# A change to a kernel

A Trainium2 kernel in Tile. Each change is traced through the code before it is run; then its result is given, and at the end why.

## The inputs

From the reference program:

~~~python
D_MODEL = 1024
BATCH = 1
SEQ = 512
DEPTH = 2
GRID_W = 64
CTX_LEN = 256
N_MIXERS = 4
EPS = 1e-6
ROPE_THETA = 10000.0
Q_BLOCK = 128
NEG_INF = -1e30
MLA_HEADS = 16
MLA_NOPE = 64
MLA_ROPE = 32
MLA_QK = MLA_NOPE + MLA_ROPE
MLA_V = 64
MLA_Q_LORA = 384
MLA_KV_LORA = 256
S5_GROUP = 16
S5_GROUPS = D_MODEL // S5_GROUP
S5_STATE = 64
S5_DT_MIN = 1e-3
S5_DT_MAX = 1e-1
NA_HEADS = 16
NA_HEAD_DIM = D_MODEL // NA_HEADS
NA_WIN_H = 8
NA_WIN_W = 16
GQA_HEADS = 8
GQA_KV_HEADS = 2
GQA_HEAD_DIM = D_MODEL // GQA_HEADS
FFN_HIDDEN = -(-(8 * D_MODEL) // (3 * 256)) * 256
kernel_name = 'hybrid_interleaved_mla_s5_natten_gqa_dit'
~~~

The reference program's inputs, by name, type and shape:

~~~text
x: float32 [1, 512, 1024]
c: float32 [1, 1024]
ctx: float32 [1, 256, 1024]
c_ctx: float32 [1024]
ada_w: float32 [2, 1024, 6144]
ada_b: float32 [2, 6144]
norm_mix: float32 [2, 1024]
norm_ffn: float32 [2, 1024]
ffn_w_in: float32 [2, 1024, 5632]
ffn_w_out: float32 [2, 2816, 1024]
mla_w_in: float32 [1, 1024, 672]
mla_g_q: float32 [1, 384]
mla_g_kv: float32 [1, 256]
mla_w_uq: float32 [1, 384, 1536]
mla_w_ukv: float32 [1, 256, 2048]
mla_g_qn: float32 [1, 96]
mla_g_kn: float32 [1, 96]
mla_w_o: float32 [1, 1024, 1024]
s5_a_re: float32 [1, 2, 64, 64]
s5_a_im: float32 [1, 2, 64, 64]
s5_log_dt: float32 [1, 2, 64]
s5_b_re: float32 [1, 2, 64, 64, 16]
s5_b_im: float32 [1, 2, 64, 64, 16]
s5_c_re: float32 [1, 2, 64, 16, 64]
s5_c_im: float32 [1, 2, 64, 16, 64]
s5_d: float32 [1, 1024]
s5_w_glu: float32 [1, 1024, 2048]
na_w_qkv: float32 [0, 1024, 3072]
na_g_qn: float32 [0, 64]
na_g_kn: float32 [0, 64]
na_rpb: float32 [0, 16, 15, 31]
na_w_o: float32 [0, 1024, 1024]
gqa_w_qkv: float32 [0, 1024, 1536]
gqa_g_qn: float32 [0, 128]
gqa_g_kn: float32 [0, 128]
gqa_w_o: float32 [0, 1024, 1024]
~~~

## The kernel

This version passes the check below. Parts that the changes do not touch are left out, as marked.

~~~python
import math
from contextlib import ExitStack
import numpy as np
import concourse.bass as bass
import concourse.tile as tile
from concourse import mybir
from concourse._compat import with_exitstack
F32 = mybir.dt.float32
F32R = mybir.dt.float32r
AF = mybir.ActivationFunctionType
ALU = mybir.AluOpType
AX = mybir.AxisListType
PSUM = bass.MemoryType.PSUM
P = 128
D = 1024
KT = D // P
NL = 512
NC = 256
T = NL + NC
NT = T // P
# ... lines 21 to 30 stand in the diff
NOPE = 64
ROPE = 32
QK = NOPE + ROPE
DV = 64
QL = 384
KVL = 256
HT = 22
HBLK = [(0, 8), (8, 15), (15, 22)]
CONSTS = [("cc", 2 * KT), ("ident", P), ("gnorm", 4 * KT), ("ada_b", 96), ("gqk", 2), ("grope", 4 * ROPE),
          ("s5_d", KT), ("i16", 16)]
@with_exitstack
def trunk_kernel(ctx: ExitStack, tc: tile.TileContext, ins: dict, outs: dict):
    nc = tc.nc
    const = ctx.enter_context(tc.tile_pool(name="const", bufs=1, reuse_waits="tile"))
    wst = ctx.enter_context(tc.tile_pool(name="wst", bufs=1, reuse_waits="tile"))
    def pool(name, **kw):
        return tc.tile_pool(name=name, bufs=1, reuse_waits="tile", **kw)
    banks = ExitStack()
    cur = {}
    def use_banks(name, two, one):
        banks.close()
        cur["pool"] = banks.enter_context(tc.tile_pool(name=name, bufs=1, space=PSUM, reuse_waits="tile"))
        cur["n"] = (two, one)
    def ps2(name):
        return cur["pool"].tile([P, 1024], F32, tag="s2", name=name, bufs=cur["n"][0])
    def ps1(name):
        return cur["pool"].tile([P, 512], F32, tag="s1", name=name, bufs=cur["n"][1])
    use_banks("psum_z", 3, 2)
    def split_by(eng, hi, lo, src, pin=False):
        ins_ = nc.scalar.activation(hi, src, AF.Copy)
        if pin:
            tc.keep_in_program_order(ins_)
        eng.tensor_tensor(lo, src, hi.bitcast(F32), ALU.subtract)
    def split(hi, lo, src, pin=False):
        split_by(nc.vector, hi, lo, src, pin)
    more = {"pool": None}
    def load(src, cols, name, extra=False):
        pool_, tag = (more["pool"], "x") if extra and more["pool"] else (wst, "w")
        raw = pool_.tile([P, cols], F32, tag=f"{tag}_raw", name=f"wr_{name}", bufs=2)
        nc.sync.dma_start(raw, src)
        return raw, cols, name, pool_, tag
    def halve(w):
        raw, cols, name, pool_, tag = w
        hi = pool_.tile([P, cols], F32R, tag=f"{tag}_hi", name=f"wh_{name}", bufs=2)
        lo = pool_.tile([P, cols], F32R, tag=f"{tag}_lo", name=f"wl_{name}", bufs=2)
        split(hi, lo, raw, stream.pinned)
        return hi, lo
    def weight(src, cols, name):
        return halve(load(src, cols, name))
    class Stream:
        def __init__(self, specs):
            self.specs = iter(specs)
            self.loaded, self.split = [], []
            self.held = self.pinned = False
        def ahead(self, depth):
            while len(self.loaded) < depth and not self.held:
                spec = next(self.specs, None)
                if spec is None:
                    self.held = True
                    break
                self.loaded.append(load(*spec))
        def take(self):
            depth = 4 if more["pool"] else 2
            while len(self.split) < depth:
                self.ahead(depth)
                if not self.loaded:
                    break
                self.split.append(halve(self.loaded.pop(0)))
            self.ahead(depth)
            return self.split.pop(0)
# ... lines 101 to 104 left out
    for name_, n_ in CONSTS:
        views[name_] = packed[:, at : at + n_]
        at += n_
# ... lines 108 to 138 left out
    def ada_finish(layer, q, m4, acc=None):
# ... lines 140 to 147 left out
        to, b = (two(m[:, 0:16]), two(b[:, 0:16])) if mixed else (pairs(z[:, 4 * q : 4 * q + 4]) for z in (m, b))
        nc.vector.tensor_tensor(to, got, b.to_broadcast([P, 2, 2, 2]), op=ALU.add)
        if mixed or q in (2, 3) or layer == 0 and q in (8, 9):
            w_, a = (0, 8) if q < 4 else (1, 32)
            k = slice(2 * q, 2 * q + 2) if mixed else slice(4 * q - a, 4 * q - a + 4)
# ... lines 153 to 156 left out
    def ada_m4(layer, q, pool_=None):
        return (pool_ or pm).tile([P, P], F32, tag="ada_m", name=f"adam_{layer}_{q}", bufs=2)
    def ada_step(layer, q, r, w, m4):
        acc = ps1(f"ada_{layer}_{q}_{r}")
        ada_products(acc, w, r, True, True)
        if r == 0:
            nc.scalar.activation(m4, acc[:, 0:P], AF.Copy)
# ... lines 164 to 167 left out
    def ada_rest(pool_):
# ... lines 169 to 180 left out
        for j, (layer, q, h) in enumerate(todo):
# ... lines 182 to 187 left out
            if h == 0:
                m4 = ada_m4(layer, q, pool_)
                nc.scalar.activation(m4, acc[:, 0:P], AF.Copy)
# ... lines 191 to 197 left out
            yield
        ada_finish(*due)
        yield
    def ada_rows(pool_, f0, f1, n_):
        cb = pool_.tile([P, D], F32, tag="ada_c", name=f"ada_c{f0}")
        nc.sync.dma_start(cb, ins["cl"].broadcast_to([P, D]))
        nc.scalar.activation(cb, cb, AF.Silu)
        ws = {}
        def fetch(f):
            if f < f1:
                ws[f] = pool_.tile([P, D], F32, tag="ada_t", name=f"adat_{f}", bufs=n_)
                nc.sync.dma_start(ws[f], ins["ada_t"][f - 24])
        for f in range(f0, f0 + n_):
            fetch(f)
        yield
        for a in range(f0, f1, n_):
            for f in range(a, min(a + n_, f1)):
                w = ws.pop(f)
                tc.keep_in_program_order(nc.vector.scalar_tensor_tensor(
                    w, w, 1.0, cb, op0=ALU.mult, op1=ALU.mult, accum_out=mods[1][:, f, 0:1]))
                fetch(f + n_)
            if a + n_ < f1:
                yield
        m = mods[1][:, f0:f1, 0:1]
        nc.vector.tensor_add(m, m, ada_b[:, 1, f0:f1].unsqueeze(2))
        if f0 == 24:
            a = amods[3][:, :, 0:1]
            nc.vector.tensor_scalar_add(a, mods[1][:, 32:40, 0:1], 1.0)
            nc.vector.tensor_mul(a, a, gnorm[:, 3].unsqueeze(2))
        yield
# ... lines 228 to 250 left out
    class Norm:
# ... lines 252 to 265 left out
        def bcast(self):
# ... lines 267 to 275 left out
            bc = (ps2 if self.n > 512 else ps1)(f"bc{name}")
            dg = self.square(f"dg{name}")
            for i in range(nt):
                d = dg[:, i * P : (i + 1) * P]
                nc.vector.tensor_scalar(d, ident, r[:, i : i + 1], None, op0=ALU.mult)
                self.end = nc.tensor.matmul(bc[:, i * P : (i + 1) * P], ones, d, start=True, stop=True)
            return bc
    def modulate(part, which, shift, hh, hl, bc, tiles):
        v, a, b = part
        for k in range(KT):
            t = tiles[k % len(tiles)](f"hm{which}_{a}_{k}", b - a)
            nc.vector.tensor_mul(t, x[:, k, a:b], bc[:, : b - a])
# ... lines 288 to 311 left out
    with pool("pa") as pa:
# ... lines 313 to 320 left out
        def quad(q):
            acc = ps1(f"ada_0_{q}")
            for r in range(4):
                t = (4 * q + r) % 5
                w = (raw_tile(("w_raw", "w_hi", "w_lo")[t], f"adaw_0_{q}_{r}") if t < 3 else
                     pa.tile([P, 1024], F32, tag="ada", name=f"adaw_0_{q}_{r}", bufs=4))
# ... lines 327 to 329 left out
            nc.scalar.activation(m4, acc[:, 0:P], AF.Copy)
# ... lines 331 to 339 left out
        def x_norm(ci):
            x = xs[ci]
            bc = ps1(f"bc0_{ci}")
# ... lines 343 to 347 left out
            for i in range(2):
                for h in range(2):
                    nc.tensor.matmul(bc[:, 256 + i : 257 + i], sa[:, h, i * P : (i + 1) * P], ones[:, 0:1],
                                     start=(h == 0), stop=(h == 1))
            r = pa.tile([P, 2], F32, tag="rs", name=f"rs0_{ci}", bufs=2)
            nc.vector.tensor_scalar(r, bc[:, 256:258], 1.0 / D, EPS, op0=ALU.mult, op1=ALU.add)
            pow_mhalf(r, r)
            for i in range(2):
                dg = pa.tile([P, P], F32, tag="dg", name=f"dg0_{ci}_{i}", bufs=2)
                nc.vector.tensor_scalar(dg, ident, r[:, i : i + 1], None, op0=ALU.mult)
                nc.tensor.matmul(bc[:, i * P : (i + 1) * P], ones, dg, start=True, stop=True)
            nc.vector.tensor_mul(x, x, bc[:, 0:CH].unsqueeze(1).to_broadcast([P, KT, CH]))
# ... lines 360 to 371 left out
        def z_products(i, z, ks):
            hh, hl = halves[i // 2]
            sl = slice((i % 2) * P, (i % 2 + 1) * P)
# ... lines 375 to 408 left out
        def z_turn(i, zn):
            sl = slice(i * P, (i + 1) * P)
# ... lines 411 to 417 left out
        for i in range(NT):
# ... lines 419 to 437 left out
            if i == NT - 2:
                w0s = [weight(ins["mla_w_ukv"][0], 2 * 512, "ukv0"), weight(ins["mla_w_uq"][0][:, :768], 768, "uq0_0")]
                uq_raw = load(ins["mla_w_uq"][0][:, 768:], 384, "uq0_768")[0]
# ... lines 441 to 447 left out
    with pool("pc") as pc:
        class Group:
# ... lines 450 to 467 left out
            def keys(self, i):
# ... lines 469 to 472 left out
                sl = slice(i * P, (i + 1) * P)
# ... lines 474 to 478 left out
                nc.scalar.activation(kvs, kv.rearrange("p (h d) -> p h d", h=4), AF.Copy)
                ss = self.rstd(kvs[:, :, :NOPE], NOPE, f"k{g}_{i}", kss[:, i : i + 1], 1.0)
                hi = self.v[:, i, :, 0, :]
                nc.scalar.activation(hi, kvs[:, :, NOPE:], AF.Copy)
                nc.gpsimd.tensor_tensor(self.v[:, i, :, 1, :], kvs[:, :, NOPE:], hi.bitcast(F32), ALU.subtract)
                for j in range(2):
                    hs = slice(2 * j, 2 * j + 2)
# ... lines 486 to 491 left out
            def queries(self, i):
# ... lines 493 to 496 left out
                sl = slice(i * P, (i + 1) * P)
                q = ps1(f"q{g}_{i}")[:, :384]
                for k in range(3):
                    qwh, qwl = self.wq[k // 2]
                    ws = slice(384 * (k % 2), 384 * (k % 2) + 384)
# ... lines 502 to 504 left out
                nc.scalar.activation(qs, q.rearrange("p (h d) -> p h d", h=4), AF.Copy)
# ... lines 506 to 520 left out
                for j in range(2):
                    hs = slice(2 * j, 2 * j + 2)
# ... lines 523 to 528 left out
            def normalise(self):
                g, st = self.g, {}
                def start():
                    rec = pr.tile([P, NT, 4], F32, tag="rec", name=f"rec{g}")
                    st["r"] = pr.tile([P, NT, 8], F32, tag="rhl", name=f"rhl{g}")
                    for i in (slice(0, 4), slice(4, NT)):
                        nc.vector.reciprocal(rec[:, i], self.rsum[:, i])
                        split(st["r"][:, i, 0:4].bitcast(F32R), st["r"][:, i, 4:8], rec[:, i])
                def turn(c):
# ... lines 538 to 541 left out
                    nc.scalar.activation(st[c], rt[:8, : 2 * P], AF.Copy)
                def scale(c):
                    bc = ps1(f"rb{g}_{c}").rearrange("p (j t) -> p j t", j=2)
                    for j in range(2):
                        nc.tensor.matmul(bc[:, j], hselr[:, j, :], st[c], start=True, stop=True)
                    o = of[:, 2 * g : 2 * g + 2, 2 * c * P : 2 * (c + 1) * P]
                    nc.vector.tensor_mul(o, o, bc)
                return [start] + [lambda c=c, f=f: f(c) for c in range(3) for f in (turn, scale)]
        class Head:
# ... lines 551 to 553 left out
            def turn(self, j, halves=(0, 1)):
# ... lines 555 to 557 left out
                hi, lo = self.t[j]
                g = gqk[:, j : j + 1]
                for c in halves:
# ... lines 561 to 563 left out
                    cs = slice(384 * c, 384 * c + 384)
                    nc.scalar.activation(hi[:, cs], tp, AF.Copy, scale=g)
                    nc.vector.scalar_tensor_tensor(lo[:, cs], tp, g, hi[:, cs].bitcast(F32),
                                                   op0=ALU.mult, op1=ALU.subtract)
            def scores(self, i):
# ... lines 569 to 571 left out
                sl = slice(i * P, (i + 1) * P)
# ... lines 573 to 585 left out
            def turn_p(self, i, p):
                nkt = NT if i < 4 else 2
                n_ = i % 4
                if n_ == 0:
# ... lines 590 to 592 left out
                for c in range(0, nkt, 3):
# ... lines 594 to 598 left out
                    dh = self.ph[:, c : c + m, n_ * P : (n_ + 1) * P]
                    dl = self.pl[:, c : c + m, n_ * P : (n_ + 1) * P]
                    nc.scalar.activation(dh, pt3, AF.Copy)
                    nc.vector.tensor_sub(dl, pt3, dh.bitcast(F32))
                return (lambda ph=self.ph, pl=self.pl: self.values(i == 5, ph, pl)) if i in (3, 5) else None
            def values(self, isc, ph, pl):
# ... lines 605 to 612 left out
                nc.scalar.activation(o, oo[64:128, :], AF.Copy)
# ... lines 614 to 619 left out
        ada = ada_tasks(0, range(4, QUADS), lambda name: raw_tile("w_raw", name))
        for i, t in enumerate(proj[: NT + 3]):
            t()
            if i in EARLY:
                ada.pop(0)()
            if i == NT:
                head.turn(1)
        head.turn(0, (0,))
        bg0 = proj[NT + 3 :] + [lambda h=head: h.turn(0, (1,))]
# ... lines 629 to 638 left out
        for g in range(4):
            nxt = Group(g + 1) if g < 3 else None
            proj = nxt.tasks() if nxt else []
            for hd in range(4):
                following = Head(grp, hd + 1) if hd < 3 else (Head(nxt, 0) if nxt else None)
                turns = [lambda j=j: following.turn(j) for j in range(2)] if following else []
# ... lines 645 to 653 left out
                if len(ada) > left + 1:
                    bg.insert(1, ada.pop(0))
                if len(ada) > left:
                    bg.append(ada.pop(0))
# ... lines 658 to 670 left out
            advance(0)
        last = prev.normalise()
        for i in (0, 1, 3):
            last[i]()
        while product:
            advance(0)
    mla.close()
    use_banks("psum_b", 3, 2)
    px = ctx.enter_context(pool("px"))
    x = px.tile([P, KT, T], F32, tag="x", name="x")
    nc.scalar.dma_start(x[:, :, :NL], ins["xT"])
    nc.scalar.dma_start(x[:, :, NL:], ins["cT"])
    def residual(acc, part, m, gate):
        v, a, b = part
        nc.vector.scalar_tensor_tensor(x[:, m, a:b], acc, gate[:, m, v : v + 1], x[:, m, a:b],
                                       op0=ALU.mult, op1=ALU.add)
    def accs_for(parts, name, n=1):
        if len(parts) == 1:
            ts = [ps2(f"{name}_{j}") for j in range(0, n, 2)]
            w = parts[0][2] - parts[0][1]
            return [[ts[j // 2][:, 512 * (j % 2) : 512 * (j % 2) + w]] for j in range(n)]
        ts = [ps2(f"{name}_{j}") for j in range(n)]
        return [[t[:, 512 * i : 512 * i + b - a] for i, (_, a, b) in enumerate(parts)] for t in ts]
    def passes(accs, w, ops, i, k, first, last):
        wh, wl = (z[:, i * P : (i + 1) * P] for z in w)
        for st, lo, s, e in ((wh, 0, first, False), (wh, 1, False, False), (wl, 0, False, last)):
            for acc, xs in zip(accs, ops):
                nc.tensor.matmul(acc, st, xs[lo][:, k, :], start=s, stop=e)
    def linear(accs, w, ops, n=KT):
        for k in range(n):
            passes(accs, w, ops, k, k, k == 0, k == n - 1)
    def part_of(t, part):
        return t[:, :, part[1] : part[2]]
    BLOCKS = ([(0, 5), (5, 10), (10, 14), (14, 18), (18, 22)], [(0, 8), (8, 15), (15, 22)])
    def ffn_specs(layer):
        for bi, (b0, b1) in enumerate(BLOCKS[layer]):
            for ht in range(b0, b1):
                for j in range(2):
                    yield ins["ffn_w_in"][layer, ht, j], KT * P, f"wi{layer}_{ht}_{j}", layer * j > 0
            for m in range(KT):
                yield (ins["ffn_w_out"][layer, m, :, b0:b1, :].rearrange("p a b -> p (a b)"), (b1 - b0) * P,
                       f"wo{layer}_{bi}_{m}", layer * m % 2 > 0)
    def specs():
        for p_ in range(2):
            for m in range(KT):
                yield ins["mla_w_o"][m], KT * P, f"wmo{p_}_{m}", m % 2 == 0 and p_ + m > 0
        yield from ffn_specs(0)
        yield None
        for p_ in range(2):
            for m in range(1, KT):
                for j in range(2):
                    yield ins["s5_w_glu"][m, j], KT * P, f"wg{p_}_{m}_{j}", m * j > 0
        yield from ffn_specs(1)
    stream.specs = iter(specs())
    def ffn(layer, parts, pf, first, ops, hooks, norm=None, ahead=None):
        blocks = BLOCKS[layer]
        n = parts[-1][2]
        ub = max(b - a for a, b in blocks)
        gate = mod(layer, 5)
        for bi, (b0, b1) in enumerate(blocks):
            uh = pf.tile([P, ub, n], F32R, tag="uh", name=f"uh{layer}_{bi}")
            ul = pf.tile([P, ub, n], F32R, tag="ul", name=f"ul{layer}_{bi}")
            uops = [(part_of(uh, p_), part_of(ul, p_)) for p_ in parts]
            for ht in range(b0, b1):
                if ht == 0:
                    firsts = first()
                if ht < len(firsts):
                    ab = firsts[ht]
                else:
# ... lines 740 to 745 stand in the diff
                    nc.scalar.activation(sa[:, a:b], acc, AF.Silu)
                    nc.vector.tensor_mul(u[:, a:b], accb, sa[:, a:b])
                split(uh[:, ht - b0, :], ul[:, ht - b0, :], u)
                next(hooks, None)
            for m in range(KT):
                w = stream.take()
                acc, = accs_for(parts, f"fo{layer}_{bi}_{m}")
# ... lines 753 to 759 stand in the diff
                    if m == 3:
                        ahead()
                if layer and b1 == HT:
                    nc.sync.dma_start(outs["out"][:, m, :], x[:, m, :NL])
    def begin(ab, ws, i, ops, ks=range(KT)):
        for k in ks:
            for acc, w in zip(ab, ws):
                passes([acc[i]], w, [ops], k, k, k == 0, k == KT - 1)
    with pool("pd") as pd:
        def pair(name, part, tags):
            return [pd.tile([P, KT, part[2] - part[1]], F32R, tag=f"{t}{part[0]}", name=f"{name}{t}{part[0]}") for t in tags]
        o_ops = [pair("o", p_, ("hh", "hl")) for p_ in PARTS]
        def o_split(i, ks):
            for k in ks:
                split(o_ops[i][0][:, k], o_ops[i][1][:, k], of[:, k, PARTS[i][1] : PARTS[i][2]])
        o_split(0, range(6))
        last[2]()
        last[4]()
        o_split(0, (6, 7))
        last[5]()
        last[6]()
        o_split(1, range(KT))
        right.close()
        ops = []
        with pool("wx") as wx:
            tiles = [lambda nm, n, p_=p_: p_.tile([P, T], F32, tag="sq", name=nm, bufs=2)[:, :n] for p_ in (pd, wx)]
            more["pool"] = wx
            for p_, op in zip(PARTS, o_ops):
                norm = Norm(wx if p_[0] else pd, p_[2] - p_[1], f"1_{p_[0]}", None if p_[0] else T, "sqc" if p_[0] else "sq")
                early = {}
                if p_[0] == 0:
                    for m in range(3):
                        early[m] = accs_for([p_], f"mo{p_[0]}_{m}")[0], stream.take()
                        for k in range(6):
                            passes(*early[m], [op], k, k, k == 0, False)
                for m in range(KT):
                    if m in early:
                        acc, w = early[m]
                        for k in (6, 7):
                            passes(acc, w, [op], k, k, False, k == 7)
                    else:
                        acc, = accs_for([p_], f"mo{p_[0]}_{m}")
                        linear(acc, stream.take(), [op])
                    residual(acc[0], p_, m, mod(0, 2))
                    norm.add(m, x[:, m, p_[1] : p_[2]])
                if p_[0]:
                    f0 = accs_for(PARTS, "f0_0", 2), [stream.take() for _ in range(2)]
                    begin(*f0, 0, ops[0], range(5))
                hp = pair("h", p_, ("hh", "hl"))
                bc = norm.bcast()
                modulate(p_, 1, mod(0, 3), *hp, bc, tiles)
                ops.append(hp)
            norm1 = norm
            more["pool"] = None
        with pool("pf0") as pf:
            def first():
                ab, ws = f0
                with tc.issue_after(norm1.end.ins):
                    begin(ab, ws, 0, ops[0], range(5, KT))
                begin(ab, ws, 1, ops[1])
                return [ab]
            pp = right.enter_context(pool("pp", side="right"))
            def hooks0():
# ... lines 823 to 831 stand in the diff
                pq_ = right.enter_context(pool("ps5w", side="right"))
                mix["pool"] = pq_
                mix["params"] = s5_params(nc, pq_, sp)
# ... lines 835 to 841 stand in the diff
                    raw = load(ins["s5_w_glu"][0, j], KT * P, f"wg0_0_{j}")[0]
# ... lines 843 to 849 stand in the diff
                for a, v, c in chunk_columns(x[:, 0, :]):
                    nc.vector.tensor_scalar(hw[:, :, c], a, amods[2][:, 0, v : v + 1], None, op0=ALU.mult)
                mix["ht"] = ps2("s5ht0")
                for t in range(8):
                    nc.tensor.transpose(mix["ht"][:, t * P : (t + 1) * P], hw[:, t, :], ident)
                group = pq_.tile([P, 8], F32, tag="s0g", name="s0g")
                nc.vector.tensor_reduce(group, ident.rearrange("p (g c) -> p g c", c=16), AX.X, ALU.add)
                sg = pq_.tile([P, KT, 8, 2], F32, tag="s0s", name="s0s")
                for v in range(2):
                    nc.vector.tensor_tensor(sg[:, :, :, v], group.unsqueeze(1).to_broadcast([P, KT, 8]),
                                            mod(1, 0)[:, :, v : v + 1].to_broadcast([P, KT, 8]), ALU.mult)
                sel = pq_.tile([P, 16, 8], F32, tag="s0e", name="s0e")
                nc.vector.tensor_copy(sel, views["i16"].unsqueeze(2).to_broadcast([P, 16, 8]))
                sp_ = ps1("s0p")
                nc.tensor.matmul(sp_[:, 0 : 16 * KT], sel.rearrange("p c s -> p (c s)"),
                                 sg.rearrange("p k g v -> p (k g v)"), start=True, stop=True)
                mix["shift"] = pq_.tile([P, KT, 8, 2], F32, tag="s0t", name="s0t")
                nc.vector.tensor_copy(mix["shift"].rearrange("p k g v -> p (k g v)"), sp_[:, 0 : 16 * KT])
            def chunk_roots(norm):
                ss = ps1("ss2")
                for j, src in enumerate(norm.apart):
                    for t in range(8):
                        for q, o in enumerate((NL + 32 * t, 64 * t, 64 * t + 32, NL + 32 * t)):
                            nc.tensor.matmul(ss[32 * q : 32 * q + 32, t : t + 1], src[:, o : o + 32], ones[:, 0:1],
                                             start=(j == 0 and t == 0), stop=(j == LASTS and t == 7),
                                             tile_position=(0, 32 * q), skip_group_check=True)
                r = mix["r"] = mix["pool"].tile([P, 8], F32, tag="s0r", name="s0r")
                nc.vector.tensor_scalar(r, ss[:, 0:8], 1.0 / D, EPS, op0=ALU.mult, op1=ALU.add)
                pow_mhalf(r, r)
            sp, mix = {}, {}
            it = hooks0()
            norm = Norm(pd, T, "2")
            ffn(0, PARTS, pf, first, ops, it, norm, ahead)
        chunk_roots(norm)
    with pool("pg") as pg:
        def pair_tile(name):
            return pg.tile([P, 2, 2, NL], F32R, tag="pair", name=name, bufs=KT // 2)
        third = [pair_tile(f"s5_2_{j}").bitcast(F32).rearrange("p a b c -> p (a b c)") for j in range(3)]
        pairs = []
        class Gated:
            def __init__(self, lo, a, b):
                self.lo, self.a, self.b = lo, a, b
            def __getitem__(self, at):
                return pairs[at[1] // 2][:, self.lo, at[1] % 2, self.a : self.b]
        gated = lambda a, b: (Gated(0, a, b), Gated(1, a, b))
        with pool("ps5") as pq:
            def glu_ahead(kt):
                if kt == 3:
                    stream.held = False
                    stream.ahead(2)
                if kt == KT - 1:
                    both.extend(accs_for([(0, 0, NL)], "gl_0", 2))
                    first_unit(range(6))
            def first_unit(ks):
                for k in ks:
                    for acc, w in zip(both, mix["w0"]):
                        passes(acc, w, [gated(0, NL)], k, k, k == 0, k == KT - 1)
            both = []
            s5_mixer(tc, nc, pq, ps1, ps2, ins, x, ones, amods[2], mod(1, 0), sp, mix, ident, third, lambda kt: pairs.append(pair_tile(f"g{kt}")) or pairs[-1], glu_ahead, split)
            first_unit((6, 7))
        right.close()
        with pool("ph", side="right") as ph, ExitStack() as wx:
            more["pool"] = wx.enter_context(pool("wx1"))
            hh = ph.tile([P, KT, NL], F32R, tag="hh", name="hh_f1")
            hl = ph.tile([P, KT, NL], F32R, tag="hl", name="hl_f1")
            tiles = [lambda nm, n: ph.tile([P, n], F32, tag="hm", name=nm, bufs=4)]
            for p_ in HALVES:
                _, a, b = p_
                norm = Norm(ph, b - a, f"3_{a}")
                for m in range(KT):
# ... lines 920 to 939 left out
            with pool("pf1") as pf:
                ffn(1, [(0, 0, NL)], pf, first1, [(hh, hl)], ada_rows(pf, 40, 48, 2))
    banks.close()
def s5_prep(nc, const, pp, ps1, ins, ident, dsk, i16, sp):
# ... lines 944 to 949 left out
    V = nc.vector
    ts, tt, stt = V.tensor_scalar, V.tensor_tensor, V.scalar_tensor_tensor
# ... lines 952 to 955 left out
    def horner(out, x, cs):
        ts(out, x, cs[0], None, op0=ALU.mult)
        for c in cs[1:]:
# ... lines 959 to 979 left out
    yield
# ... lines 981 to 1005 left out
    V.memset(apr[:, 0, :], 1.0)
    V.memset(api[:, 0, :], 0.0)
# ... lines 1008 to 1022 left out
    yield
# ... lines 1024 to 1027 left out
    V.reciprocal(rd, rd)
# ... lines 1029 to 1039 left out
    tt(r8, r8, r8, ALU.mult)
    tt(r8, r8, r8, ALU.mult)
    sp["r8"] = r8
    hr, hi = new((P, 9, n), "hr"), new((P, 9, n), "hi")
    gr, gi = new((P, 12, n), "gr"), new((P, 12, n), "gi")
    ts(sin[:, 32:64], sin[:, 32:64], -1.0, None, op0=ALU.mult)
    cr, ci = cos, sin
    for j in range(3):
        tt(r, cr, cr, ALU.mult)
        tt(r2, ci, ci, ALU.mult)
        stt(q, cr, 2.0, ci, op0=ALU.mult, op1=ALU.mult)
        tt(hr[:, 1, :], r, r2, ALU.subtract)
        V.tensor_copy(hi[:, 1, :], q)
        cr, ci = hr[:, 1, :], hi[:, 1, :]
    for xr, xi in ((hr, hi), (gr, gi)):
        V.memset(xr[:, 0, :], 1.0)
        V.memset(xi[:, 0, :], 0.0)
    times(hr, hi, 2, 1, 1)
    times(hr, hi, 3, 1, 2)
    times(hr, hi, 5, 1, 4)
    V.tensor_copy(gr[:, 1, :], hr[:, 8, :])
    V.tensor_copy(gi[:, 1, :], hi[:, 8, :])
    times(gr, gi, 2, 1, 1)
    times(gr, gi, 3, 1, 2)
    times(gr, gi, 5, 1, 4)
    times(gr, gi, 9, 1, 3)
    yield
    dram = lambda name, shape: nc.dram_tensor(name, shape, F32, kind="Internal").ap()
    sp["en"] = dram("s5_en", [KT, P, 2, 2 * 4 * 96])
    sp["win"] = dram("s5_win", [KT, P, 2, 1024])
    sp["wout"] = dram("s5_wout", [KT, P, 2, 2, 512])
    sp["e"] = dram("s5_e", [KT, P, 240])
    sp["t"] = dram("s5_t", [KT, P, 1024])
    bds = []
    for j in range(2):
        bd = [pp.tile([P, 4, 32], F32, tag=f"bd{j}{c}", name=f"bd{j}{c}") for c in range(2)]
        for b in bd:
            nc.gpsimd.memset(b, 0.0)
        bds.append(bd)
    def outer(eng, a, b, shape, tiles, conj=False):
        full = [P, 4, *shape]
        ar, ai = (z.unsqueeze(3).to_broadcast(full) for z in a)
        br, bi = (z.unsqueeze(2).to_broadcast(full) for z in b)
        cnt[0] += 1
        t1, t2 = (pp.tile(full, F32, tag=f"ot{j}", name=f"ot{j}_{cnt[0]}") for j in range(2))
        orr, oi = tiles
        eng.tensor_tensor(t1, ar, br, ALU.mult)
        eng.tensor_tensor(t2, ai, bi, ALU.mult)
        eng.tensor_tensor(orr, t1, t2, ALU.add if conj else ALU.subtract)
        eng.tensor_tensor(t1, ar, bi, ALU.mult)
        eng.tensor_tensor(t2, ai, br, ALU.mult)
        eng.tensor_tensor(oi, t2, t1, ALU.subtract if conj else ALU.add)
    qp = lambda z: z.rearrange("p x q -> p q x")
    made = {}
    def load(kt, d):
        bc = made["bc", kt, d] = pp.tile([P, 4, 4, 16], F32, tag="bc", name=f"bc{kt}_{d}", bufs=4)
        nc.sync.dma_start(bc, ins["s5_bc"][kt, d])
    def elements(kt, d):
        cs = slice(32 * d + 4 * kt, 32 * d + 4 * kt + 4)
        bc = made["bc", kt, d]
        ts(bc[:, 3], bc[:, 3], -1.0, None, op0=ALU.mult)
        b3, t3 = ([new((P, 4, 16), f"{x}{c}") for c in range(2)] for x in ("bb", "bt"))
        f3 = [z[:, cs].unsqueeze(2).to_broadcast([P, 4, 16]) for z in (fr, fi)]
        tt(t3[0], bc[:, 0], f3[0], ALU.mult)
        tt(t3[1], bc[:, 1], f3[1], ALU.mult)
        tt(b3[0], t3[0], t3[1], ALU.subtract)
        tt(t3[0], bc[:, 1], f3[0], ALU.mult)
        tt(t3[1], bc[:, 0], f3[1], ALU.mult)
        tt(b3[1], t3[0], t3[1], ALU.add)
# ... lines 1109 to 1124 stand in the diff
        v = made["v", kt, d]
        for c in range(2):
            for g in range(2):
                half, rows = (c, slice(64 * g, 64 * g + 64)) if d in APART else (g, slice(64 * c, 64 * c + 64))
                nc.sync.dma_start(sp["wout"][kt, rows, d, half],
                                  v[c][64 * g : 64 * g + 64].rearrange("p a b x -> p (a b x)"))
    def matrices(kt, d):
        w, v, bc, bd = made.pop(("w", kt, d)), made.pop(("v", kt, d)), made.pop(("bc", kt, d)), bds[d]
        if d == 0:
            made["e", kt] = pp.tile([P, 240], F32, tag="e", name=f"e{kt}"), new((P, 16), "ed")
        e, k0 = made["e", kt]
        wts = made["wts", kt, d] = new((P, 2, 4 * P), "big", 3)
        for h in range(2):
            wt = ps1(f"wt{kt}_{d}_{h}")
            for q_ in range(2):
                for c in range(2):
                    o = (2 * q_ + c) * P
                    nc.tensor.transpose(wt[:, o : o + P], w[c][:, 2 * h + q_].rearrange("p a b -> p (a b)"), ident)
            nc.scalar.activation(wts[:, h], wt, AF.Copy)
        kps = ps1(f"kps{kt}_{d}")
        for c in range(2):
            for part in range(2):
                for q_ in range(4):
                    out, tp = slice(32 * q_, 32 * q_ + 32), dict(tile_position=(0, 32 * q_), skip_group_check=True)
                    if part == 0:
                        nc.tensor.matmul(kps[out, 0:P], bd[c][:, q_, :], v[c][:, q_].rearrange("p a b -> p b a"),
                                         start=(c == 0), stop=False, **tp)
                    else:
                        nc.tensor.matmul(kps[out, P : P + 16], bd[c][:, q_, :], bc[:, 2 + c, q_, :],
                                         start=False, stop=(c == 1), **tp)
        if d == 0:
            nc.scalar.activation(e[:, 128:240], kps[:, 0:112], AF.Copy)
            stt(k0, i16, dsk[:, kt : kt + 1], kps[:, P : P + 16], op0=ALU.mult, op1=ALU.add)
        else:
            nc.scalar.activation(e[:, 0:112], kps[:, 16:P], AF.Copy)
            tt(e[:, 112:128], k0, kps[:, P : P + 16], ALU.add)
    def store_matrices(kt, d):
        nc.sync.dma_start(sp["win"][kt, :, d, :], made.pop(("wts", kt, d)).rearrange("p a b -> p (a b)"))
        if d == 1:
            nc.sync.dma_start(sp["e"][kt], made.pop(("e", kt))[0])
    def toeplitz(kt, d):
        if d == 0:
            return
        tr_ = made["tr", kt] = new((P, 8, 8, 16), "big", 3)
        er = sp["e"][kt].rearrange("(g c) x -> c g x", c=16)
        for s in range(8):
            nc.sync.dma_start(tr_[s : P : 8].rearrange("p g t c -> p g (t c)"), er[:, :, (7 - s) * 16 : (7 - s) * 16 + P])
    def turn(kt, d):
        if d == 0:
            return
        tr_, to = made.pop(("tr", kt)), new((P, 8, 16, 8), "big", 3)
        for j in range(2):
            gs = slice(4 * j, 4 * j + 4)
            nc.scalar.activation(to[:, gs].rearrange("p g c t -> p g t c"), tr_[:, gs], AF.Copy)
        made["to", kt] = to
    def store_turned(kt, d):
        if d == 1:
            nc.sync.dma_start(sp["t"][kt], made.pop(("to", kt)).rearrange("p g c t -> p (g c t)"))
    units = [(kt, d) for kt in range(KT) for d in range(2)]
# ... lines 1184 to 1195 stand in the diff
        if kt in tiles:
            return tiles.pop(kt)
        if where is None:
            win = pq.tile([P, 2, 4, 2, P], F32, tag="win", name=f"s5win{kt}", bufs=2)
            wout = pq.tile([P, 2, 2, 4, P], F32, tag="wout", name=f"s5wout{kt}", bufs=2)
            en = pq.tile([P, 2, 2, 4, 96], F32, tag="en", name=f"s5en{kt}", bufs=2)
        else:
            win = where[0].rearrange("p (d q c x) -> p d q c x", d=2, q=4, c=2)
            wout = where[1].rearrange("p (d c q x) -> p d c q x", d=2, c=2, q=4)
            en = where[2][:, : 2 * 2 * 4 * 96].rearrange("p (d c q j) -> p d c q j", d=2, c=2, q=4)
        tm = pq.tile([P, 8, P], F32, tag="tm", name=f"s5t{kt}", bufs=2)
        nc.sync.dma_start(win.rearrange("p d q c x -> p d (q c x)"), sp["win"][kt])
        nc.sync.dma_start(en.rearrange("p d c q j -> p d (c q j)"), sp["en"][kt])
        nc.sync.dma_start(wout.rearrange("p d c q x -> p d c (q x)"), sp["wout"][kt])
        nc.sync.dma_start(tm.rearrange("p g x -> p (g x)"), sp["t"][kt])
        tiles[kt] = win, wout, en, tm
        return tiles[kt]
    return get
def chunk_columns(z):
    lat, con = (a.rearrange("p (s j) -> p s j", s=8) for a in (z[:, :NL], z[:, NL:]))
    return (lat, 0, slice(32, 96)), (con, 1, slice(0, 32)), (con, 1, slice(96, P))
def s5_mixer(tc, nc, pq, ps1, ps2, ins, x, ones, amod, shift, sp, mix, ident, third, pair, background, split):
    V, G = nc.vector, nc.gpsimd
    st = {}
    params = mix["params"]
    decay = []
    for d in range(2):
        ts = [pq.tile([P, 4, 96], F32, tag=f"dec{d}_{j}", name=f"dec{d}_{j}") for j in range(2)]
        for t in ts:
            G.memset(t[:, :, 95 * d : 95 * d + 1], 0.0)
        decay.append(ts)
    def feed(kt):
        hs = pq.tile([P, P, 8], F32, tag="hs", name=f"s5hs{kt}")
        if kt:
            hw = mix["pool"].tile([P, 8, P], F32, tag="hw", name=f"hw{kt}")
            for a, v, c in chunk_columns(x[:, kt, :]):
                nc.scalar.activation(hw[:, :, c], a, AF.Copy, scale=amod[:, kt, v : v + 1])
            ht = ps2(f"s5ht{kt}")
            for s in range(8):
                nc.tensor.transpose(ht[:, s * P : (s + 1) * P], hw[:, s, :], ident)
            for s in range(8):
                nc.scalar.activation(hs[:, :, s], ht[:, s * P : (s + 1) * P], AF.Copy, scale=mix["r"][:, s : s + 1])
        else:
            V.tensor_tensor(hs, mix["ht"].rearrange("p (s x) -> p x s", s=8),
                            mix["r"].unsqueeze(1).to_broadcast([P, P, 8]), ALU.mult)
        up = ps2(f"s5up{kt}")
        for g in range(8):
            nc.tensor.transpose(up[:, g * P : (g + 1) * P], hs[:, 16 * g : 16 * g + 16, :].rearrange("p c s -> p (c s)"), ident)
        u = pq.tile([P, 8, P], F32, tag="u", name=f"s5u{kt}", bufs=3)
        sh = mix["shift"][:, kt]
        cols = lambda z: (z[:, :, 32:96], z.rearrange("p g (a j) -> p g a j", j=32)[:, :, ::3, :])
        for v, (o, a) in enumerate(zip(cols(u), cols(up.rearrange("p (g j) -> p g j", g=8)))):
            if kt:
                for g in range(8):
                    nc.scalar.activation(o[:, g], a[:, g], AF.Identity, bias=sh[:, g, v : v + 1])
            else:
                s_ = sh[:, :, v : v + 1]
                V.tensor_tensor(o, a, (s_.unsqueeze(3) if v else s_).to_broadcast(list(o.shape)), ALU.add)
        st[kt] = u
    def drive(kt, d):
        u = st[kt]
        if d == 0:
            st["m", kt] = params(kt)
        win, wout, en, tm = st["m", kt]
        xp = ps2(f"s5x_{kt}_{d}")
        xx = xp.rearrange("p (c z) -> p c z", c=2)[:, :, :384].rearrange("p c (q j) -> p c q j", q=4)
        o = 32 * d
        for c in range(2):
            for q in range(4):
# ... lines 1265 to 1270 left out
        V.tensor_mul(both.rearrange("p e c q j -> p e c (q j)"), flat(xx).unsqueeze(1).to_broadcast([P, 2, 2, 384]),
# ... lines 1272 to 1276 left out
        tc.keep_in_program_order(nc.scalar.activation(decay[d][kt % 2][:, :, 1 - d : 96 - d], r, AF.Copy))
        st["p", d] = pa, er_, ei_
    def scan(kt, d):
# ... lines 1280 to 1282 left out
        for c in range(2):
            V.tensor_tensor_scan(flat(go[:, c]), flat(decay[d][kt % 2]), flat(pa[:, c]), 0.0, ALU.mult, ALU.add)
        wsl = slice(1, 65) if d else slice(31, 95)
# ... lines 1286 to 1288 left out
        V.tensor_mul(ta, gw, er_)
        G.tensor_tensor(tb, gw, ei_, ALU.mult)
        h = pq.tile([P, 2, 4, 64], F32, tag="h", name=f"s5h_{kt}_{d}", bufs=4)
        if d in APART:
            V.tensor_sub(h[:, 0], ta[:, 0], tb[:, 1])
            G.tensor_tensor(h[:, 1], tb[:, 0], ta[:, 1], ALU.add)
        else:
            for g in range(2):
                sl = slice(64 * g, 64 * g + 64)
                V.tensor_sub(h[0:64, g], ta[sl, 0], tb[sl, 1])
                G.tensor_tensor(h[64:128, g], tb[sl, 0], ta[sl, 1], ALU.add)
        st["h", kt, d] = h
    def readout(kt):
        _, wout, _, tm = st.pop(("m", kt))
        u, hs = st.pop(kt), [st.pop(("h", kt, d)) for d in range(2)]
        y = [ps1(f"s5y{kt}_{o}")[:, : 2 * P].rearrange("p (g x) -> p g x", g=2) for o in range(2)]
        for h_ in range(2):
            for o in range(2):
                for ga in range(2):
                    g = 4 * ga + 2 * h_ + o
                    nc.tensor.matmul(y[o][64 * ga : 64 * ga + 64, h_, :], u[:, g, 32:96], tm[:, g, :],
                                     start=True, stop=False, tile_position=(0, 64 * ga))
            for d in range(2):
                if d in APART:
                    for c in range(2):
                        for o, ga in ((0, 0), (1, 1), (0, 1), (1, 0)):
                            rows, q = slice(64 * o, 64 * o + 64), 2 * ga + h_
                            nc.tensor.matmul(y[o][64 * ga : 64 * ga + 64, h_, :], hs[d][rows, c, q, :], wout[rows, d, c, q, :],
                                             start=False, stop=(d + c == 2), tile_position=(64 * o, 64 * ga))
                else:
                    for o in range(2):
                        for ga in range(2):
                            q = 2 * ga + h_
                            nc.tensor.matmul(y[o][64 * ga : 64 * ga + 64, h_, :], hs[d][:, o, q, :], wout[:, d, o, q, :],
                                             start=False, stop=(d == 1), tile_position=(0, 64 * ga))
        if kt % 2 == 0:
            st["ys"] = pq.tile([P, 2, 512], F32, tag="ys", name=f"s5ys{kt}")
        ys = st["ys"].rearrange("p k (g o x) -> p k o g x", o=2, x=P)
        for o in range(2):
            nc.scalar.activation(ys[:, kt % 2, o], y[o], AF.Gelu_apprx_tanh)
        if kt % 2 == 0:
            return
        ys = st["ys"]
        yt = ps2(f"s5yt{kt}")
        yc = ys.rearrange("p k (x t) -> p t (k x)", t=8)
        for t in range(8):
            nc.tensor.transpose(yt[:, t * P : (t + 1) * P], yc[:, t, :], ident)
        yt = yt.rearrange("p (t a j) -> p a t j", t=8, a=2)
        g = pair(kt)
        split(*(g[:, j].rearrange("p a (t j) -> p a t j", t=8) for j in range(2)), yt)
    params(2, third)
    feed(0)
    for kt in range(KT):
# ... lines 1342 to 1347 left out
        if kt:
            readout(kt - 1)
# ... lines 1350 to 1353 left out
    readout(KT - 1)
# ... lines 1355 to 1359 left out
def prepare(i):
# ... lines 1361 to 1382 left out
    gr = np.stack([gq[NOPE:], gk[NOPE:], gq[NOPE:][sw], gk[NOPE:][sw]])
    o["grope"] = np.ascontiguousarray(np.broadcast_to(gr[None], (P, 4, ROPE)))
# ... lines 1385 to 1422 left out
def kernel(**inputs):
    import concourse.bacc as _bacc
    import concourse.tile as _tile
    from concourse.bass_utils import run_bass_kernel_spmd as _run
# ... lines 1427 to 1437 left out
~~~

## The check

Each version is built for the chip and then run in the instruction-level simulator with its race detector on. The run must end, and the outputs must be finite and agree with the reference within bounds. A version can fail by a data race, a semaphore race, a deadlock, NaN or inf, wrong values, a read of memory that it has not written, or a refusal by the build. The simulator fills memory that was never written with NaN and refuses most reads of bytes that still belong to an earlier tile. Tile gives a tile its slot at its first write; tiles of one tag take their slots in the order in which the code first writes them, while other ready work may be reordered; a deadlock over slots is found when the kernel is built. The race detector takes semaphore waits and drains, with what follows from them, as order. Queue order serves between TensorE's matmuls and transposes, except in the row-tile case below; on another engine it does not order a compute instruction's write after an earlier compute instruction's read, whatever the distance. It also counts as data races, when nothing orders them, two engines on one PSUM bank and 32-partition quadrant, reads included; two matmuls from different row tiles of one tiling mode into one bank and quadrant; and two Pool instructions in which different Q7 cores both read or both write the same 16 partitions, the cores being counted from each operand's start partition. A wait on an engine's compute instruction covers its earlier compute instructions. Most reads of SBUF or PSUM bytes last written under another tensor's name are refused, padding included.

## Change 1, to the kernel above

~~~diff
--- before.py
+++ after.py
@@ -21,10 +21,10 @@
 EPS = 1e-6
 SKEW = 2
 SHARE = (4, 4, 3)
-EXTRA = (1, 4, 6)
+EXTRA = ((0, 1, 2, 3, 4, 5, 6, 7), (1, 4, 6))
 QUADS = 10
 LASTS = 2
-HOOKS = 28
+HOOKS = 73
 APART = (0, 1)
 EARLY = (1, 2, 3, 4, 5, 6, 7, 8)
 HEADS = 16
@@ -740,6 +740,8 @@
                     ab = accs_for(parts, f"f{layer}_{ht}", 2)
                     for acc in ab:
                         linear(acc, stream.take(), ops)
+                        if layer == 0:
+                            next(hooks, None)
                 sa = pf.tile([P, n], F32, tag="sa", name=f"sa{layer}_{ht}", bufs=1)
                 u = pf.tile([P, n], F32, tag="u", name=f"u{layer}_{ht}", bufs=1 + layer)
                 for acc, accb, (_, a, b) in zip(*ab, parts):
@@ -753,7 +755,7 @@
                 linear(acc, w, uops, b1 - b0)
                 for z, p_ in zip(acc, parts):
                     residual(z, p_, m, gate)
-                if m in EXTRA:
+                if m in EXTRA[layer]:
                     next(hooks, None)
                 if norm is not None and b1 == HT:
                     norm.add(m, x[:, m, :])
@@ -823,9 +825,10 @@
                 prep = s5_prep(nc, const, pp, ps1, ins, ident, views["s5_d"], views["i16"], sp)
                 ada = ada_rest(pp)
                 for j in range(HOOKS):
-                    for _ in range(25 * (j + 1) // HOOKS - 25 * j // HOOKS):
+                    for _ in range(67 * (j + 1) // HOOKS - 67 * j // HOOKS):
                         next(prep, None)
-                    next(ada, None)
+                    if j % 4 == 0:
+                        next(ada, None)
                     yield
                 assert next(prep, None) is None and next(ada, None) is None
                 right.close()
@@ -835,7 +838,9 @@
                 for kt in range(2):
                     mix["params"](kt)
                 with pool("rows", side="right") as pv:
-                    yield from ada_rows(pv, 24, 40, 3)
+                    for _ in ada_rows(pv, 24, 40, 3):
+                        for _ in range(3):
+                            yield
                 pq_ = right.enter_context(pool("ps5v", side="right"))
                 mix["w0"] = []
                 for j in range(2):
@@ -843,7 +848,8 @@
                     w = [pq_.tile([P, KT * P], F32R, tag=f"w0{c}{j}", name=f"w0{c}{j}") for c in "hl"]
                     split_by(nc.gpsimd, *w, raw)
                     mix["w0"].append(w)
-                    yield
+                    for _ in range(3):
+                        yield
             def ahead():
                 pq_ = mix["pool"]
                 hw = pq_.tile([P, 8, P], F32, tag="hw", name="hw0")
@@ -1109,16 +1115,20 @@
         bd = bds[d]
         for c in range(2):
             for g in range(2):
-                nc.gpsimd.tensor_copy(bd[c][64 * g : 64 * g + 64, :, 16 * g : 16 * g + 16],
-                                      b3[c][64 * g : 64 * g + 64])
+                nc.scalar.activation(bd[c][64 * g : 64 * g + 64, :, 16 * g : 16 * g + 16],
+                                     b3[c][64 * g : 64 * g + 64], AF.Copy)
         ps = [qp(z[:, 0:8, cs] if d else z[:, 0:8, cs][:, ::-1, :]) for z in (apr, api)]
         w = made["w", kt, d] = [new((P, 4, 16, 8), f"w{c}", 2) for c in range(2)]
         outer(V, b3, ps, (16, 8), w)
+    def readout(kt, d):
+        cs, bc = slice(32 * d + 4 * kt, 32 * d + 4 * kt + 4), made["bc", kt, d]
         ps = [qp(z[:, 1:9, cs][:, ::-1, :] if d else z[:, 1:9, cs]) for z in (apr, api)]
         v = made["v", kt, d] = [new((P, 4, 16, 8), f"v{c}", 2) for c in range(2)]
-        outer(nc.gpsimd, [bc[:, 2], bc[:, 3]], ps, (16, 8), v, True)
+        outer(V, [bc[:, 2], bc[:, 3]], ps, (16, 8), v, True)
+    def phases(kt, d):
+        cs = slice(32 * d + 4 * kt, 32 * d + 4 * kt + 4)
         en = made["en", kt, d] = new((P, 2, 4, 12, 8), "en")
-        outer(nc.gpsimd, [qp(z[:, :, cs]) for z in (gr, gi)], [qp(z[:, 0:8, cs]) for z in (hr, hi)], (12, 8),
+        outer(V, [qp(z[:, :, cs]) for z in (gr, gi)], [qp(z[:, 0:8, cs]) for z in (hr, hi)], (12, 8),
               [en[:, 0], en[:, 1]])
     def store(kt, d):
         nc.sync.dma_start(sp["en"][kt, :, d, :], made.pop(("en", kt, d)).rearrange("p c a b x -> p (c a b x)"))
@@ -1184,12 +1194,14 @@
     for unit in units[:2]:
         load(*unit)
     yield
-    line = [(5, store_turned), (4, turn), (3, toeplitz), (2, store_matrices), (1, store), (-2, load), (1, matrices), (0, elements)]
+    line = [[(5, store_turned), (4, turn), (3, toeplitz), (2, store_matrices), (1, store), (-2, load), (0, elements)],
+            [(1, matrices), (0, readout)], [(0, phases)]]
     for n_ in range(len(units) + 5):
-        for lag, f in line:
-            if 0 <= n_ - lag < len(units):
-                f(*units[n_ - lag])
-        yield
+        for part in line:
+            for lag, f in part:
+                if 0 <= n_ - lag < len(units):
+                    f(*units[n_ - lag])
+            yield
 def s5_params(nc, pq, sp):
     tiles = {}
     def get(kt, where=None):
~~~

### Trace

1. The diff, hunk by hunk.
   - `EXTRA` becomes a pair of tuples indexed by layer, and `HOOKS` goes from 28 to 73.
   - `ffn` calls `next(hooks, None)` after each `linear` of an `ht`, for layer 0 only. It falls between the two accumulators `ab` (PSUM tag s2).
   - `if m in EXTRA[layer]` selects the hooks of the output loop.
   - `hooks0` advances `prep` 67 times over 73 hooks, and `ada` only when `j % 4 == 0`.
   - `ada_rows` yields and the `w0` yields are tripled (pools rows and ps5v, tag w_raw).
   - `bd` copies move from GpSimd to `nc.scalar.activation`.
   - `elements` splits into `elements`, `readout` and `phases`, and all `outer` calls now run on V (tags w, v, en, ot0, ot1).
   - `line` becomes three parts with a yield after each, and `matrices` now follows `elements`.

2. `prep` count. The four printed yields ahead of the loop, and `len(units) + 5` = 21 iterations, gave 25, the old constant. Now 4 + 3·21 = 67, the new constant. The sum of `67 * (j + 1) // 73 - 67 * j // 73` telescopes to 67. At the 67th `next` the generator stands on the yield after n_ = 20, part 2, so all stores are issued. The assert cannot detect an unfinished generator, since a bare `yield` also returns None. The counts therefore have to be right by themselves, and this one is.

3. Total hooks in layer 0. `first()` returns one entry, so ht 0 gives 1 hook and each other ht gives 3.
   - Block 0: 1 + 12 + 8 = 21.
   - Block 1: 15 + 8 = 23, reaching 44.
   - Blocks 2, 3 and 4: 12 + 8 = 20 each, reaching 64, 84, 104.

   Demand: 73, then `ada_rows(pv, 24, 40, 3)` with 1 + 5 + 1 = 7 yields, tripled to 21, then 2·3 = 6. That is 100 yields, with the 101st call ending the generator; 104 suffices. `right.close()` comes at hook 74, inside ht 17. `ahead()` at m = 3 of block 4 follows hook 84 + 12 + 4 = 100, by which time `mix["pool"]`, both params and both `w0` are set.

4. Does `ada` get enough calls? j = 0, 4, ..., 72 gives 19. The list `todo` is left out. Layer 0 has quads 10 and 11 past `QUADS`, and layer 1 has tiles 0 to 23 ahead of `ada_rows` at 24, six quads. Eight quads with two halves make 16 items plus the last yield, 17. That fits 19 with two spare, if h has two values. The list itself is not printed, so this remains a reading of the printed bounds.

5. Is the gate written before its read? `gate = mod(layer, 5)` is f 40..47, quads 10 and 11, read in block 0 by `residual(z, p_, m, gate)`. Before m = 0 there are now 13 hooks (j = 0..12), so four `ada` calls, where there were five. If a finished quad waits as `due` for the next item, as the trailing `ada_finish(*due)` suggests, quad 10 is finished in call 3 (j = 8) and quad 11 in call 5 (j = 16). Residuals m = 0..3 need only quad 10. Hook j = 13 follows m = 0, and j = 16 follows m = 3, just ahead of m = 4, which reads f 44. This fits exactly, given layer 0 first and no leading yield. Those lines are left out, so it is an exposure and not a shown fault.

6. `elements(n)` before `matrices(n-1)`: is anything overwritten? `bds[d]` alternates with d, so units n and n-1 use different pairs. `w` has 2 buffers: w(n) takes the slot of w(n-2), whose reader `matrices(n-2)` ran in iteration n-1. `v` is written in `readout(n)`, after `matrices(n-1)` in the same part. `bc` has 4: n-1, n, n+1, n+2 are live, and n+2 takes n-2's slot, already read. No tag needs a later program step to free itself.

7. Dictionary keys and `en`. `store(n-1)` runs in part 0 and pops `en(n-1)`, made in part 2 of iteration n-1. It reads `made["v"]`, which `matrices(n-1)` pops only in part 1. `matrices(n-1)` pops w, v and bc, all present. `en(n)` follows the store of `en(n-1)`, so even a single buffer serves. Tag big keeps its order: to, tr, wts. For n = 0, units -1 and below fail the range test; for n = 16 only lagged entries run.

8. Engine legality. `outer(V, ...)` uses the same [P, 4, 16, 8] broadcasts, reversed steps included, that already ran on V for `w`; the en form is [P, 4, 12, 8] in F32 SBUF. All start at partition 0, so no two inputs start in different quadrants. The `activation` Copy on `bd` is F32 SBUF to SBUF with partitions 64g on both sides, and writes the blocks that `matrices` reads under the same name. The zeros beside them come from the GpSimd memset; Tile places waits for these changed engines. No Pool instruction is added, so no new core overlap.

9. A hook between the two `linear` calls. `ab` holds two s2 tiles of three; the hook's `wt`, `kps` and `ada` accumulators are s1 tiles, each evacuated by ScalarE or V without needing `ab`. The bank of the open group belongs to a different tile, so `first_mm` of a transpose cannot clear its bits. By the Trainium skill's PSUM page, clearing stays within the bank and quadrants written. No conflict.

10. `w0` raws. Hook 95, after the second `linear` of ht 21, calls `load` while the stream has two raws loaded (fo1, fo2). The third w_raw tile waits for the split of fo1, written later in program order. Does that split wait on `w0`? It needs w_hi and w_lo slots, released by matmuls of ht 21, and not `w0`. The later raw of fo3 takes whichever slot fo2's split or the `w0` split frees first, and the `w0` split needs only its own ps5v tiles. The old order at m = 4 also had two loaded raws (6 and 7) ahead of it. No cycle closes.

11. Pool stack. rows closes on hook 95 before ps5v opens, and ps5w stays below. `ahead()` now takes ps5w tiles with ps5v open; previously hook 35 left rows open above it at that moment, so allocating below an open pool is not new. No new tag or larger shape arises.

12. Weighing. Counts, slots and keys close. The riskiest access is the gate read of m = 4 in block 0, if quad 11 is finished as late as hook j = 16, one step earlier; `EXTRA[0]` with every m then closes it as far as printed. If the unseen `ada_rest` finished quad 11 one call beyond j = 16, that read would meet unwritten memory. The forecast is a pass.

Verdict before the run: it passes the check (chance of passing: 79 in 100).

### Result

The version passed the check. It also gave the right result on a Trainium2 chip.

## Why change 1 passed

A near version read memory that it had not written, or went out of bounds:

~~~text
RuntimeError: Attempt to read data for psum tensor gl_0_0_13677 (id: 701) accessed memory that's potentially conflicting with
  - s5yt5_13556 (line 55, id: 696)
~~~

From that version to this one:

~~~diff
--- before.py
+++ after.py
@@ -25,5 +25,5 @@
 QUADS = 10
 LASTS = 2
-HOOKS = 80
+HOOKS = 73
 APART = (0, 1)
 EARLY = (1, 2, 3, 4, 5, 6, 7, 8)
~~~

The pass rests on the hook budget of `ffn(0, ...)`. With `HOOKS = 73`, `hooks0` needs 73 yields, then 3·7 = 21 for `ada_rows(pv, 24, 40, 3)`, then 2·3 = 6 for the two `w0` weights: 100 yields. Layer 0 offers 21 + 23 + 20 + 20 + 20 = 104 calls. The second `mix["w0"].append(w)` runs in call 98.

The near version's `HOOKS = 80` needs 107. Its first `w0` pair is appended in call 102, and the second would come in call 105, which never happens. `zip(both, mix["w0"])` in `first_unit` then stops after one accumulator, without an error. `accs_for([(0, 0, NL)], "gl_0", 2)` puts both accumulators in the two 512-column halves of one PSUM tile, so the second half is never written under that name. The message names `gl_0_0` read over bytes of `s5yt5`, an earlier PSUM tile; the reading line is left out, so the second half is the likely address. The deciding rule is the check's: most reads of bytes last written under another tensor's name are refused. How the near version behaves on a chip: not run.

The trace in hindsight. The forecast was right. Step 3 decided it: its 100 yields against 104 calls recount correctly, and it tests that both `w0` weights exist by call 100. Step 12 ranked the gate read as riskiest, while the near run shows that the tight margin is the hook total. Steps 4 and 5 rested on the left-out `todo` and `ada_rest` lines. The result settles step 5's doubt over the second gate quad, step 4's doubt whether `ada` gets enough calls (19 in the loop, and one more made by the assert itself), and step 10's question about a slot cycle on `w_raw`.

To carry over. When a change re-paces a generator that is driven by `next(hooks, None)`, count all its yields against all the calls in the driving loops, since unfinished work is dropped silently. Then see which later `zip` or read assumes that the last item was made.
